# Three attention mixers, feed-forward, mLSTM and dilated attention over 512 tokens

A Trainium2 kernel in Tile, and a series of changes to it. Each change is traced through the code, then its result is given.

The kernel carries 512 tokens through a three-branch mixer, a feed-forward block, an mLSTM layer and dilated attention, with the projections' operands split into a high and a low part that `mm3` multiplies on the tensor engine. Weight units of 1024 columns are fetched from `W` by `pre` and handed out by `w`. Projections such as `fm_g` accumulate into one-bank PSUM tiles, yield halfway and again after their evacuation; `weave` runs such a fill for as many steps as the attention code in `main` yields. Vector, scalar and GpSimd instructions evacuate, normalise and gate the results in SBUF. Dependencies follow from the order in which the code issues reads and writes of each tile, so the step counts of `main` and the fill decide whether a tile is written before it is read.

## The inputs

The reference program's inputs, by name, type and shape:

~~~text
x: float32 [1, 512, 1024]
mem: float32 [1, 256, 1024]
rel_bias: float32 [32, 8]
g_mix_pre: float32 [1, 1024]
w_in: float32 [1, 1024, 7240]
b_gate: float32 [1, 3072]
g_mem: float32 [1, 1024]
w_mem_kv: float32 [1, 1024, 1024]
w_up_a: float32 [1, 512, 1024]
w_up_b: float32 [1, 512, 1024]
w_up_c: float32 [1, 512, 1024]
w_out: float32 [1, 1024, 1024]
g_mix_post: float32 [1, 1024]
g_ffn_pre: float32 [1, 1024]
w_ffn_in: float32 [1, 1024, 5632]
w_ffn_out: float32 [1, 2816, 1024]
g_ffn_post: float32 [1, 1024]
p_2: float32 [2, 1, 512, 256]
norm_a_2: float32 [1, 1024]
w_in_a_2: float32 [1, 1024, 4104]
conv_a_2: float32 [1, 4, 1024]
b_gate_a_2: float32 [1, 8]
hnorm_a_2: float32 [1, 1024]
w_out_a_2: float32 [1, 1024, 1024]
norm_kv_2: float32 [1024]
w_kv_2: float32 [1024, 1024]
knorm_2: float32 [128]
norm_b_2: float32 [1, 1024]
w_in_b_2: float32 [1, 1024, 2048]
qnorm_b_2: float32 [1, 128]
w_out_b_2: float32 [1, 512, 1024]
ple_norm_2: float32 [2, 1024]
w_ple_gate_2: float32 [2, 1024, 1024]
w_ple_2: float32 [2, 256, 1024]
~~~

## The kernel

This version passes the check below. Parts that the changes do not touch are left out, as marked.

~~~python
import math
from contextlib import ExitStack
import numpy as np
import concourse.bass as bass
import concourse.tile as tile
from concourse import mybir
from concourse import bass_isa
F32 = mybir.dt.float32
F32R = mybir.dt.float32r
BF = mybir.dt.bfloat16
AF = mybir.ActivationFunctionType
OP = mybir.AluOpType
PSUM = bass.MemoryType.PSUM
RMAX = bass_isa.ReduceOp.max
T = 512
EPS = 1e-6
NEG = -1e30
SENT = -3e38
EXPLN, SIGM, SILU = "natural_log_exp_and_others", "sigmoid_and_others", "silu_and_others"
LOWEST = -1e38
VEC = {}
_o = 0
# ... lines 23 to 28 left out
NV = _o
CST = {n: 128 * i for i, n in enumerate(
    ["ident", "ones", "stickneg", "chunkneg", "causneg"])}
NCST = 128 * len(CST)
TOFF = [0, 512, 1024, 896]
TW = [512, 384, 256, 128]
QOFF = [896, 1024, 512, 0]
# ... lines 36 to 63 left out
class K:
# ... lines 65 to 71 left out
    def pool(s, name, bufs=1, space=None, ctx=None):
        kw = {"space": space} if space is not None else {}
        return (ctx or s.ctx).enter_context(s.tc.tile_pool(name=name, bufs=bufs, **kw))
    def mark(s, name):
        pass
    def table(s, name):
# ... lines 78 to 84 left out
    def after(s, i, j):
        s.tc.add_manual_dep(i.ins, j.ins.name, mybir.DependencyInfo(
            mybir.DependencyClass.NoSync, mybir.DependencyReason.DATA), reason="table set")
    def act(s, out, in_, func, **kw):
        i = s.nc.scalar.activation(out, in_, func, **kw)
        s.after(i, s.fence)
        s.since.append(i)
    def mm(s, out, l, r, start=False, stop=False):
        s.nc.tensor.matmul(out, l, r, start=start, stop=stop, skip_group_check=True)
    def mm3(s, out, l, r, start=False, stop=False):
        s.mm(out, l[0], r[0], start=start)
        s.mm(out, l[0], r[1])
        s.mm(out, l[1], r[0], stop=stop)
    def pre(s, *spec):
# ... lines 99 to 101 left out
        if u < 2:
            s.wbuf = s.wraw.tile([128, 2, 1024], F32, name="wraw")
            nc.sync.dma_start(s.wbuf[:, 0, :], s.A["W"][u])
            raw = s.wbuf[:, 0, :]
        else:
            if u % 2 == 0:
                s.wbuf = s.wraw.tile([128, 2, 1024], F32, name="wraw")
                nc.sync.dma_start(s.wbuf, s.A["W"][u:u + 2].rearrange("u p c -> p u c"))
            raw = s.wbuf[:, u % 2, :]
        hi = s.whp.tile([128, 1024], F32R, name="wh")
        lo = s.wlp.tile([128, 1024], F32R, name="wl")
# ... lines 113 to 123 left out
    def w(s, *spec):
        if spec not in s.ready:
            s.pre(*spec)
        return s.ready.pop(spec)
    def blk(s, u, b, m=128):
        return (u[0][:, b * m:(b + 1) * m], u[1][:, b * m:(b + 1) * m])
    def fm_g(s, spec, xs, evac, n=T, m=128):
        u = s.w(*spec)
        ps = s.dps.tile([128, T], F32, name="dps")
        for k in range(8):
            s.mm3(ps[:m, :n], s.blk(u, k, m), (xs[0][:, k, :n], xs[1][:, k, :n]), k == 0, k == 7)
            if k == 3:
                yield
        evac(ps)
        yield
    def fm(s, *args, **kw):
        for _ in s.fm_g(*args, **kw):
            pass
    def fm4_g(s, wname, c0s, xs, evac, nk=8, mid=None, banks=None):
        with ExitStack() as c:
# ... lines 144 to 146 left out
            else:
                pp = s.pool("fm4", 4, PSUM, ctx=c)
                pss = [pp.tile([128, T], F32, name="fm4") for _ in range(4)]
# ... lines 150 to 160 left out
            for m in range(4):
                evac(m, pss[m])
    def fm4(s, *args, **kw):
        s.drain(s.fm4_g(*args, **kw))
    @staticmethod
# ... lines 166 to 171 left out
    @staticmethod
    def weave(main, fill):
        for n in main:
            for _ in range(n):
                next(fill, None)
    @staticmethod
    def drain(g):
        for _ in g:
            pass
    def split(s, hi, lo, src, scale=None):
        nc = s.nc
        if scale is None:
            nc.scalar.activation(hi, src, AF.Copy)
            nc.vector.tensor_tensor(lo, src, hi.bitcast(F32), op=OP.subtract)
        else:
            nc.scalar.activation(hi, src, AF.Copy, scale=scale)
            nc.vector.scalar_tensor_tensor(lo, src, scale, hi.bitcast(F32), op0=OP.mult, op1=OP.subtract)
# ... lines 189 to 192 left out
    def ssq(s, src, n=T):
        nc = s.nc
        with ExitStack() as c:
            sqp = s.pool("sq", 2, ctx=c)
            acc = None
            for j in range(4):
                sq = sqp.tile([128, 2, T], F32, name="sq")[:, :, :n]
                nc.scalar.activation(sq, src[:, 2 * j:2 * j + 2, :n], AF.Square)
                if acc is None:
                    acc = sq
                else:
                    nc.vector.tensor_tensor(acc, acc, sq, op=OP.add)
            S = s.tmp.tile([128, T], F32, name="t512")[:, :n]
            nc.vector.tensor_tensor(S, acc[:, 0, :], acc[:, 1, :], op=OP.add)
        return S
    def rstd(s, src, n=T, D=1024, bcp=None, cols=True):
        return s.rstd_from(s.ssq(src, n), n, D, bcp, cols)
    def rstd_g(s, S, n, D, bcp=None, cols=True):
        nc = s.nc
        nt = n // 128
        ps = s.aps.tile([128, T], F32, name="aps")
        bc = (bcp or s.bcp).tile([128, T], F32, name="bc")
# ... lines 215 to 222 left out
        v = s.small.tile([128, 4], F32, name="rv")
        nc.vector.tensor_scalar(v[:, :nt], ps[:, :nt], 1.0 / D, EPS, op0=OP.mult, op1=OP.add)
        cl = (bcp or s.bcp).tile([128, 4], F32, name="cols")
        nc.gpsimd.tensor_tensor(cl[:, :nt], v[:, :nt], s.mhalf[:, :nt], op=OP.pow)
        yield
        ps2 = s.aps.tile([128, T], F32, name="aps")
# ... lines 229 to 232 left out
        return bc, cl
    def rstd_from(s, *args, **kw):
        g = s.rstd_g(*args, **kw)
        try:
# ... lines 237 to 254 left out
    def setup(s):
# ... lines 256 to 269 left out
        s.pw = [dr.tile([128, 8, T], F32, name="pw%d" % l) for l in range(2)]
        s.xs = (xsp.tile([128, 8, T], F32R, name="xh"), xsp.tile([128, 8, T], F32R, name="xl"))
        s.h = hp.tile([128, 8, T], F32, name="h")
        s.vecs = s.const.tile([128, NV], F32, name="vecs")
        s.csts = s.const.tile([128, NCST], F32, name="csts")
        s.mhalf = s.const.tile([128, 4], F32, name="mhalf")
        nc.gpsimd.memset(s.mhalf, -0.5)
        s.epsc = s.const.tile([128, 1], F32, name="epsc")
        nc.gpsimd.memset(s.epsc, EPS)
        s.identb = s.const.tile([128, 128], BF, name="identb")
        s.sticknegb = s.const.tile([128, 128], BF, name="sticknegb")
        s.chunknegb = s.const.tile([128, 128], BF, name="chunknegb")
    def mixers(s):
        nc, A = s.nc, s.A
        with ExitStack() as ph:
# ... lines 285 to 308 left out
            if s.dbg: s.dbg("merged", s.merged)
            s.mark("wout")
            for k in range(8):
                s.split(s.xs[0][:, k], s.xs[1][:, k], s.merged[:, k])
            for k in range(8):
                nc.sync.dma_start(s.h[:, k, :], A["x"][:, k, :])
            r = s.gp.tile([128, 8, T], F32, name="G")
            S = [None]
            s.fm4("w_out", [128 * m for m in range(4)], s.xs, lambda m, ps: s.post_ev(r, S, m, ps))
            for m in range(4, 8):
                s.fm(("fm", "w_out", 128 * m, 128), s.xs, lambda ps: s.post_ev(r, S, m, ps))
            s.ple_proj(0, lambda: s.post_norm(r, S, "g_mix_post"))
        if s.dbg: s.dbg("x1", s.h)
    def post_ev(s, r, S, m, ps, prev=None):
        nc = s.nc
        if prev is None:
            nc.scalar.activation(r[:, m], ps, AF.Copy)
        else:
            nc.vector.tensor_tensor(r[:, m], ps, prev, op=OP.add)
        if S[0] is None:
            S[0] = s.bcp.tile([128, T], F32, name="bc")
            nc.scalar.activation(S[0], r[:, m], AF.Square)
        else:
            t = s.tmp.tile([128, T], F32, name="t512")
            nc.scalar.activation(t, r[:, m], AF.Square)
            nc.vector.tensor_tensor(S[0], S[0], t, op=OP.add)
    def post_norm(s, r, S, g):
        nc = s.nc
        s.mark("postnorm")
        bc, _ = s.rstd_from(S[0], T, 1024, cols=False)
        for k in range(8):
            t = s.tmp.tile([128, T], F32, name="t512")
            nc.vector.scalar_tensor_tensor(t, r[:, k], s.vec(g, k), bc, op0=OP.mult, op1=OP.mult)
            nc.gpsimd.tensor_tensor(s.h[:, k], s.h[:, k], t, op=OP.add)
    def gates_g(s, b, G):
        nc = s.nc
        for m in range(8):
            yield from s.fm_g(("fm", "w_in", 4168 + 1024 * b + 128 * m, 128), s.xs,
                              lambda ps: nc.vector.tensor_tensor(G[:, m], ps, s.bc, op=OP.mult))
    def gates_sigmoid(s, b, G):
        s.table(SIGM)
        for m in range(8):
            s.act(G[:, m], G[:, m], AF.Sigmoid, bias=s.vec("b_gate", 8 * b + m))
        s.table(EXPLN)
    def up(s, wname, yh, yl, G, first):
        nc = s.nc
        s.mark("up")
        for j in range(4):
            u = s.w("rows", wname, j)
            for mm in range(2):
                m = 2 * j + mm
                ps = s.dps.tile([128, T], F32, name="dps")
                for k in range(4):
                    s.mm3(ps, s.blk(u, 4 * mm + k), (yh[:, k], yl[:, k]), k == 0, k == 3)
                if first:
                    nc.vector.tensor_tensor(s.merged[:, m], ps, G[:, m], op=OP.mult)
                else:
                    t = s.tmp.tile([128, T], F32, name="t512")
                    nc.vector.tensor_tensor(t, ps, G[:, m], op=OP.mult)
                    nc.gpsimd.tensor_tensor(s.merged[:, m], s.merged[:, m], t, op=OP.add)
    def ynew(s):
        return (s.yp.tile([128, 4, T], F32R, name="yh"), s.yp.tile([128, 4, T], F32R, name="yl"))
    def tokmajor_g(s, xs, wspecs, evac, ntt=4):
        with ExitStack() as c:
            pp = s.pool("vps", ntt, PSUM, ctx=c)
            pss = [pp.tile([128, T], F32, name="vps") for _ in range(ntt)]
            for kk in range(4):
                u = s.w(*wspecs, kk)
                for k2 in range(2):
                    k = 2 * kk + k2
                    w = (u[0][:, 512 * k2:512 * k2 + 512], u[1][:, 512 * k2:512 * k2 + 512])
                    for t in range(ntt):
                        x = (xs[0][:, k, 128 * t:128 * t + 128], xs[1][:, k, 128 * t:128 * t + 128])
                        s.mm3(pss[t], x, w, k == 0, k == 7)
                    yield
            for t in range(ntt):
                evac(t, pss[t])
    def stack(s, S, src):
        nc = s.nc
# ... lines 388 to 399 left out
    def dsa_mem(s, x, iqc):
        nc, A = s.nc, s.A
        ip = s.idxp
        s.mark("index")
        s.pool_share = 0.5
        s.score = [None] + [ip.tile([128, 128 * (t + 1)], F32, name="score%d" % t) for t in (1, 2, 3)]
        s.maskb = [s.chunknegb] + [ip.tile([128, 128 * (t + 1)], BF, name="mask%d" % t) for t in (1, 2, 3)]
        with ExitStack() as br:
            mp = s.pool("mem", 1, ctx=br)
            mkT = mp.tile([128, 4, 256], F32, name="mkT")
            mv = mp.tile([128, 2, T], F32, name="mv")
            cq = mp.tile([128, 4, T], F32, name="cq")
            mstat = {}
            with ExitStack() as c:
                wk = s.pool("iw", 2, ctx=c)
                one = s.pool("iw1", 1, ctx=c)
                iqs = [one.tile([128, T], F32R, name="iqs%d" % h) for h in range(8)]
                def ev(m, ps):
                    q = wk.tile([128, T], F32, name="q")
                    nc.vector.tensor_tensor(q, ps, s.bc, op=OP.mult)
                    s.stack(iqs[2 * m:2 * m + 2], q)
                def mid():
                    s.bc, s.cols = yield from s.rstd_g(S, T, 1024)
                S = s.ssq(x)
                s.fm4("w_in", iqc, s.xs, ev, mid=mid)
                ikh = one.tile([128, T], F32R, name="ikh")
                ikl = one.tile([128, T], F32R, name="ikl")
                iw = one.tile([128, 32], F32, name="iw")
                iwT = one.tile([8, T], F32, name="iwT")
                def ev(ps):
                    k32 = wk.tile([128, T], F32, name="q")
                    nc.vector.tensor_tensor(k32[0:64], ps[0:64], s.bc[0:64], op=OP.mult)
                    nc.vector.tensor_tensor(k32[64:128], ps[0:64], s.bc[0:64], op=OP.mult)
                    s.split(ikh, ikl, k32)
                    nc.vector.scalar_tensor_tensor(iwT, ps[64:72], 8 ** -0.5, s.bc[64:72], op0=OP.mult, op1=OP.mult)
                s.fm(("fm", "w_in", 2048, 72), s.xs, ev, m=72)
                mh, ml = s.ynew()
                mh = mh.rearrange("p a (b n) -> p (a b) n", b=2)
                ml = ml.rearrange("p a (b n) -> p (a b) n", b=2)
                mem = s.gp.tile([128, 8, T], F32, name="G")[:, :, :256]
                nc.sync.dma_start(mem, A["mem"])
                s.xsplit(mem, "g_mem", 256, to=(mh, ml))
                Sm = s.ssq(mem, 256)
                def mem_g():
                    s.mark("mem")
                    def ev(t, ps):
                        nc.scalar.activation(mv[:, t], ps, AF.Copy, scale=mstat["c"][:, t:t + 1])
                    def mid():
                        mstat["b"], mstat["c"] = yield from s.rstd_g(Sm, 256, 1024, bcp=mp)
                    yield from s.with_mid(s.tokmajor_g((mh, ml), ("tm", "w_mem_kv", 512), ev, 2), mid)
                    for h in range(4):
                        yield from s.fm_g(("fm", "w_mem_kv", 128 * h, 128), (mh, ml),
                                          lambda ps: nc.vector.tensor_tensor(mkT[:, h], ps[:, :256],
                                                                             mstat["b"][:, :256], op=OP.mult), 256)
                    for h in range(4):
                        yield from s.fm_g(("fm", "w_in", 3656 + 128 * h, 128), s.xs,
                                          lambda ps: nc.vector.tensor_tensor(cq[:, h], ps, s.bc, op=OP.mult))
                def score_g():
                    pt = s.aps.tile([128, T], F32, name="aps")
                    for t in range(4):
                        nc.tensor.transpose(pt[:, 8 * t:8 * t + 8], iwT[:, 128 * t:128 * t + 128],
                                            s.cst("ident")[0:8, 0:8])
                    nc.vector.tensor_copy(iw, pt[:, :32])
                    for h in range(8):
                        for t in (3, 2, 1):
                            n = 128 * (t + 1)
                            sp = sps.tile([128, T], F32, name="sps")
                            l = iqs[h][:, 128 * t:128 * t + 128]
                            s.mm(sp[:, :n], l, ikh[:, :n], start=True)
                            s.mm(sp[:, :n], l, ikl[:, :n], stop=True)
                            r = wk.tile([128, T], F32, name="r")
                            nc.scalar.activation(r[:, :n], sp[:, :n], AF.Relu, scale=0.125)
                            w = iw[:, 8 * t + h:8 * t + h + 1]
                            if h == 0:
                                nc.vector.tensor_scalar(s.score[t], r[:, :n], w, None, op0=OP.mult)
                            else:
                                nc.vector.scalar_tensor_tensor(s.score[t], r[:, :n], w, s.score[t],
                                                               op0=OP.mult, op1=OP.add)
                        yield 2
                sps = s.pool("sps", 2, PSUM, ctx=c)
                fill = mem_g()
                next(fill)
                next(fill)
                s.weave(score_g(), fill)
                s.drain(fill)
                if s.dbg: s.dbg("score3", s.score[3])
            s.mark("mem")
            yh, yl = s.ynew()
            G = s.gp.tile([128, 8, T], F32, name="G")
            with ExitStack() as c:
# ... lines 490 to 492 left out
                sc = 128 ** -0.5
                st = {}
                def logits(h):
                    z = wk.tile([128, 2, T], F32, name="z")
                    for m in range(2):
                        zp = zps.tile([128, T], F32, name="zps")
                        s.mm(zp, mkT[:, h, 128 * m:128 * m + 128], cq[:, h], True, True)
                        nc.scalar.activation(z[:, m], zp, AF.Copy)
                    mx = wk.tile([128, T], F32, name="mx")
                    nc.vector.tensor_tensor(mx, z[:, 0], z[:, 1], op=OP.max)
                    mb = wk.tile([128, T], F32, name="mb")
                    nc.gpsimd.partition_all_reduce(mb, mx, 128, RMAX)
                    for m in range(2):
                        nc.vector.tensor_tensor(z[:, m], z[:, m], mb, op=OP.subtract)
                    s.act(z, z, AF.Exp, scale=sc)
                    es = wk.tile([128, T], F32, name="es")
                    nc.gpsimd.tensor_tensor(es, z[:, 0], z[:, 1], op=OP.add)
                    st[h] = z, es
                def values(h):
                    e, es = st.pop(h)
                    op = ops.tile([128, T], F32, name="ops")
                    for m in range(2):
                        s.mm(op, mv[:, m, 128 * h:128 * h + 128], e[:, m], m == 0, m == 1)
                    dp = ops.tile([128, T], F32, name="ops")
                    s.mm(dp, s.cst("ones"), es, True, True)
                    rd = s.tmp.tile([128, T], F32, name="t512")
                    s.act(rd, dp, AF.Ln)
                    s.act(rd, rd, AF.Exp, scale=-1.0)
                    y = s.y32.tile([128, T], F32, name="y32")
                    nc.vector.tensor_tensor(y, op, rd, op=OP.mult)
                    if s.dbg: s.dbg("attC%d" % h, y)
                    s.split(yh[:, h], yl[:, h], y)
                def main():
                    for h in range(4):
                        logits(h)
                        yield 3
                        if h:
                            values(h - 1)
                    yield 3
                    values(3)
                fill = s.gates_g(2, G)
                s.weave(main(), fill)
                s.drain(fill)
        s.yC, s.GC = (yh, yl), G
    def dsa_topk(s):
        nc = s.nc
        for t in (1, 2, 3):
# ... lines 540 to 542 left out
            for it in range(16):
                m8 = s.small.tile([128, 8], F32, name="m8")
# ... lines 545 to 547 left out
    def stick_branch(s, br):
        nc = s.nc
        s.mark("stick")
        s.pool_share, s.hi_dve = 0.5, True
        vp = s.pool("bv", 1, ctx=br)
        v = vp.tile([128, 4, T], F32, name="v")
        keep = vp.tile([128, 1280], BF, name="keep")
        nc.gpsimd.memset(keep, 1.0)
        for c in (0, 256, 384, 768):
            nc.gpsimd.memset(keep[:, c:c + 1], 0.0)
        s.drain(s.tokmajor_g(s.xs, ("tm", "w_in", 3144),
                             lambda t, ps: nc.scalar.activation(v[:, t], ps, AF.Copy, scale=s.cols[:, t:t + 1])))
        s.gates_sigmoid(2, s.GC)
        s.up("w_up_c", s.yC[0], s.yC[1], s.GC, True)
        s.mark("stick")
# ... lines 563 to 567 left out
        yh, yl = s.ynew()
        G = s.gp.tile([128, 8, T], F32, name="G")
        pairs, st, ys = {}, {}, {}
        def proj(j):
            QS = [pr.tile([128, T], F32R, name="QS%d" % i) for i in range(2)]
            KH = pr.tile([128, 2, T], F32R, name="KH")
            KL = pr.tile([128, 2, T], F32R, name="KL")
            pairs[j] = QS, KH, KL
            def evq(ps):
                q = s.tmp.tile([128, T], F32, name="t512")
                nc.vector.scalar_tensor_tensor(q, ps, 0.125, s.bc, op0=OP.mult, op1=OP.mult)
                s.stack(QS, q)
            def evk(ps):
                k = s.tmp.tile([128, T], F32, name="t512")
                nc.vector.tensor_tensor(k, ps, s.bc, op=OP.mult)
                s.dup(KH, KL, k)
            yield from s.fm_g(("fm", "w_in", 2120 + 128 * j, 128), s.xs, evq)
            yield from s.fm_g(("fm", "w_in", 2632 + 128 * j, 128), s.xs, evk)
        def logits(h):
            j, hh = divmod(h, 2)
            QS, KH, KL = pairs[j]
            zt = zpp.tile([128, 3 * T], F32, name="z")
            z = zt[:, :1280]
            for t in (3, 2, 0, 1):
                n = 128 * (t + 1)
                o = zt[:, QOFF[t]:QOFF[t] + n]
                q = QS[hh][:, 128 * t:128 * t + 128]
                s.mm(o, q, KH[:, hh, :n], start=t != 0)
                s.mm(o, q, KL[:, hh, :n])
                s.mm(o[:, n - 128:], s.sticknegb, s.identb, stop=True)
            e = wk.tile([128, 1280], F32, name="e")
            nc.scalar.activation(e, z, AF.Abs)
            s.act(e, e, AF.Exp, scale=-1.0)
            s.act(e, e, AF.Ln, bias=1.0)
            nc.vector.scalar_tensor_tensor(e, z, 0.0, e, op0=OP.max, op1=OP.add)
            c = wk.tile([128, 1280], F32, name="c")
            nc.vector.tensor_tensor_scan(c[:, ::-1], keep, e[:, ::-1], 0.0, op0=OP.mult, op1=OP.add)
            nc.vector.tensor_tensor(c, z, c, op=OP.subtract)
            s.act(c, c, AF.Exp)
            st[h] = c
        def transp(h):
            a = st[h]
            aT = w1.tile([128, 1280], F32, name="aT")
            for lo, n, ii, pool in ((0, 512, (0,), s.aps), (512, 512, (1, 3), s.dps), (1024, 256, (2,), s.dps)):
                ps = pool.tile([128, T], F32, name=("aps" if pool is s.aps else "dps"))
# ... lines 613 to 617 left out
                nc.scalar.activation(aT[:, lo:lo + n], ps[:, :n], AF.Copy)
            st[h] = aT
        def values(h):
            j, hh = divmod(h, 2)
            a = st.pop(h)
            o = ops.tile([128, T], F32, name="o")
            for i in range(4):
                s.mm(o[:, 128 * i:], v[:, i, 128 * j:128 * j + 128], a[:, TOFF[i]:TOFF[i] + TW[i]], i == 0, i == 3)
            if hh == 0:
                ys[j] = s.y32.tile([128, T], F32, name="y32")
            r = slice(64 * hh, 64 * hh + 64)
            nc.scalar.activation(ys[j][r], o[r], AF.Copy)
            if hh:
                if s.dbg: s.dbg("attB%d" % j, ys[j])
                s.split(yh[:, j], yl[:, j], ys[j])
        def main():
            for h in range(8):
                logits(h)
                yield 2
                if h:
                    transp(h - 1)
                yield 1
                if h:
                    values(h - 1)
                yield h % 2
            yield 2
            transp(7)
            yield 1
            values(7)
        def fill():
            g = s.gates_g(1, G)
            for j in range(1, 4):
                yield from proj(j)
                for _ in range(4):
                    yield next(g)
            yield from g
        s.drain(proj(0))
        f = fill()
        next(f)
        next(f)
        s.weave(main(), f)
        s.drain(f)
        s.yB, s.GB = (yh, yl), G
    def dsa_branch(s, br):
        nc, A = s.nc, s.A
        s.mark("dsa")
        s.pool_share, s.hi_dve = 0.5, False
        vp = s.pool("av", 1, ctx=br)
        v = vp.tile([128, 4, 4, 192], F32, name="v")
        nc.gpsimd.memset(v[:, :, :, 64:128], 1.0)
        def ev(t, ps):
            p4 = ps.rearrange("p (a b c) -> p a b c", a=4, b=2)
            for b in range(2):
                nc.scalar.activation(v[:, t, :, 128 * b:128 * b + 64], p4[:, :, b, :], AF.Copy,
                                     scale=s.cols[:, t:t + 1])
        s.drain(s.tokmajor_g(s.xs, ("tm", "w_in", 1024), ev))
        s.gates_sigmoid(1, s.GB)
        s.up("w_up_b", s.yB[0], s.yB[1], s.GB, False)
        s.mark("dsa")
# ... lines 677 to 681 left out
        yh, yl = s.ynew()
        G = s.gp.tile([128, 8, T], F32, name="G")
        pairs, st, ys = {}, {}, {}
        def proj(j):
            KS = [pr.tile([128, T], F32R, name="KS%d" % i) for i in range(2)]
            QH = pr.tile([128, 2, T], F32R, name="QH")
            QL = pr.tile([128, 2, T], F32R, name="QL")
            pairs[j] = KS, QH, QL
            def evq(ps):
                q = s.tmp.tile([128, T], F32, name="t512")
                nc.vector.tensor_tensor(q, ps, s.bc, op=OP.mult)
                s.dup(QH, QL, q)
            def evk(ps):
                k = s.tmp.tile([128, T], F32, name="t512")
                nc.vector.tensor_tensor(k, ps, s.bc, op=OP.mult)
                s.stack(KS, k)
            yield from s.fm_g(("fm", "w_in", 128 * j, 128), s.xs, evq)
            yield from s.fm_g(("fm", "w_in", 512 + 128 * j, 128), s.xs, evk)
        def logits(h):
            j, hh = divmod(h, 2)
            KS, QH, QL = pairs[j]
            strip = wk.tile([128, T], F32, name="strip")
            nc.sync.dma_start(strip, A["relb"][h])
            zt = zpp.tile([128, 3 * T], F32, name="z")
            for i in (0, 1, 3, 2):
                zi = zt[:, TOFF[i]:TOFF[i] + TW[i]]
                k = KS[hh][:, 128 * i:128 * i + 128]
                s.mm(zi, k, QH[:, hh, 128 * i:], start=i != 3)
                s.mm(zi, k, QL[:, hh, 128 * i:])
                for t in range(i, 4):
                    s.mm(zi[:, 128 * (t - i):128 * (t - i) + 128],
                         s.maskb[t][:, 128 * i:128 * i + 128] if t else s.chunknegb, s.identb, stop=t == 3)
            l = wk.tile([128, 1280], F32, name="l")
            for i in range(4):
                sl = slice(TOFF[i], TOFF[i] + TW[i])
                nc.vector.scalar_tensor_tensor(l[:, sl], zt[:, sl], 0.125, strip[:, :TW[i]],
                                               op0=OP.mult, op1=OP.add)
            mx = w1.tile([128, T], F32, name="mx")
            nc.vector.tensor_copy(mx[:, :128], l[:, :128])
            nc.vector.tensor_tensor(mx[:, 128:], l[:, 128:512], l[:, 512:896], op=OP.max)
            nc.vector.tensor_tensor(mx[:, 256:], mx[:, 256:], l[:, 1024:1280], op=OP.max)
            nc.vector.tensor_tensor(mx[:, 384:], mx[:, 384:], l[:, 896:1024], op=OP.max)
            mb = wk.tile([128, T], F32, name="mb")
            nc.gpsimd.partition_all_reduce(mb, mx, 128, RMAX)
            for i in range(4):
                sl = slice(TOFF[i], TOFF[i] + TW[i])
                nc.vector.tensor_tensor(l[:, sl], l[:, sl], mb[:, 128 * i:], op=OP.subtract)
            s.act(l, l, AF.Exp)
            st[h] = l
        def values(h):
            j, hh = divmod(h, 2)
            a = st.pop(h)
            o = ops.tile([128, T], F32, name="o")
            for i in range(4):
                s.mm(o[:, 128 * i:], v[:, i, j, 64 * hh:64 * hh + 128], a[:, TOFF[i]:TOFF[i] + TW[i]],
                     i == 0, i == 3)
            if hh == 0:
                ys[j] = s.y32.tile([128, T], F32, name="y32")
            r, d = slice(64 * hh, 64 * hh + 64), slice(64 - 64 * hh, 128 - 64 * hh)
            rd = s.tmp.tile([128, T], F32, name="t512")
            s.act(rd[r], o[d], AF.Ln)
            s.act(rd[r], rd[r], AF.Exp, scale=-1.0)
            nc.vector.tensor_tensor(ys[j][r], o[r], rd[r], op=OP.mult)
            if hh:
                if s.dbg: s.dbg("attA%d" % j, ys[j])
                s.split(yh[:, j], yl[:, j], ys[j])
        def main():
            for h in range(8):
                logits(h)
                yield 3
                if h:
                    values(h - 1)
            yield 4
            values(7)
        def fill():
            g = s.gates_g(0, G)
            for j in range(1, 4):
                yield from proj(j)
                for _ in range(2):
                    yield next(g)
            yield from g
        s.drain(proj(0))
        f = fill()
        next(f)
        s.weave(main(), f)
        s.drain(f)
        s.gates_sigmoid(0, G)
        s.up("w_up_a", yh, yl, G, False)
        s.pool_share = 0.0
    def ffn(s):
        nc = s.nc
        s.mark("ffn")
        xs = s.xs
        with ExitStack() as ph:
# ... lines 776 to 778 left out
            s.xsplit(s.h, "g_ffn_pre")
            st = {}
            def mid():
                S = s.ssq(s.h)
                yield
                st["bc"] = (yield from s.rstd_g(S, T, 1024, cols=False))[0]
                s.table(SILU)
            r = rp.tile([128, 8, T], F32, name="r")
            S = [None]
            def gate(pg):
                g = wk.tile([128, T], F32, name="g")
                nc.vector.tensor_tensor(g, pg, st["bc"], op=OP.mult)
                s.act(g, g, AF.Silu)
                nc.gpsimd.tensor_tensor(g, g, st["bc"], op=OP.mult)
                return g
            for half in range(2):
                fh = fp.tile([128, 11, T], F32R, name="fh")
                fl = fp.tile([128, 11, T], F32R, name="fl")
                def act(i, g, pu):
                    f = wk.tile([128, T], F32, name="f")
                    nc.vector.tensor_tensor(f, pu, g, op=OP.mult)
                    s.split(fh[:, i], fl[:, i], f)
                i0 = 0
                gs = {}
                if half == 0:
                    def ev(m, ps):
                        if m < 2:
                            gs[m] = gate(ps)
                        else:
                            act(m - 2, gs[m - 2], ps)
                    s.fm4("w_ffn_in", [0, 128, 2816, 2944], xs, ev, mid=mid)
                    i0 = 2
                for i in range(i0, 11):
                    m = 11 * half + i
                    def evg(ps):
                        gs[i] = gate(ps)
                    s.fm(("fm", "w_ffn_in", 128 * m, 128), xs, evg)
                    s.fm(("fm", "w_ffn_in", 2816 + 128 * m, 128), xs, lambda ps: act(i, gs[i], ps))
                u = None
                for m in range(8):
                    ps = s.dps.tile([128, T], F32, name="dps")
                    for k in range(11):
                        b = 11 * m + k
                        if b % 8 == 0:
                            u = s.w("ffo", half, b // 8)
                        s.mm3(ps, s.blk(u, b % 8), (fh[:, k], fl[:, k]), k == 0, k == 10)
                    if half == 0:
                        nc.scalar.activation(r[:, m], ps, AF.Copy)
# ... lines 827 to 831 left out
    def mlstm(s):
# ... lines 833 to 835 left out
        S = s.ssq(s.h)
        with ExitStack() as ph:
# ... lines 838 to 842 left out
            qk = qp.tile([128, 8, T], F32, name="qk")
            v = qp.tile([128, 4, 1024], F32, name="v")
            nM = qp.tile([4, T], F32, name="M4")
            en = qp.tile([4, T], F32, name="en4")
            uc = qp.tile([128, 16], F32, name="uc")
            with ExitStack() as c3:
                cp = s.pool("cb", 2, ctx=c3)
                cb = [cp.tile([128, T + 4], F32, name="cb") for _ in range(2)]
# ... lines 851 to 863 left out
                ig, fg, e, one4, b, u = [gp.tile([4, T], F32, name="g%d" % i) for i in range(6)]
# ... lines 865 to 883 left out
                pt = s.aps.tile([128, T], F32, name="aps")
# ... lines 885 to 894 left out
            o = qp.tile([128, 8, T], F32, name="o")
            z = qp.tile([128, 8, T], F32, name="z")
# ... lines 897 to 903 left out
            with ExitStack() as c2:
# ... lines 905 to 908 left out
                def decay(h):
                    Mb = w2.tile([128, 2, T], F32, name="Mb")
                    for r, src in enumerate((nM, en)):
                        row = wk.tile([1, T], F32, name="row")
                        nc.sync.dma_start(row, src[h:h + 1])
                        nc.gpsimd.partition_broadcast(Mb[:, r], row)
                    E = w2.tile([128, 1280], F32, name="E")
                    for i in range(4):
                        uci = uc[:, 4 * i + h:4 * i + h + 1]
                        dg = w2.tile([128, 128], F32, name="dg")
# ... lines 919 to 923 left out
                def weights(h):
                    E, Mb = hs[h]
                    zt = zpp.tile([128, 4 * T], F32, name="z")
# ... lines 927 to 930 left out
                    ws = w2.tile([128, T], F32, name="ws")
# ... lines 932 to 936 left out
                def values(h):
                    E = hs[h][0]
                    for d in range(2):
                        nm = s.dps.tile([128, T], F32, name="dps")
                        for i in range(4):
                            s.mm(nm[:, 128 * i:], v[:, i, 256 * h + 128 * d:256 * h + 128 * d + 128],
                                 E[:, TOFF[i]:TOFF[i] + TW[i]], i == 0, i == 3)
                        nc.vector.tensor_tensor(o[:, 2 * h + d], nm, o[:, 2 * h + d], op=OP.mult)
                def norm(h):
                    _, ws, Mb = hs[h]
                    dn = s.aps.tile([128, T], F32, name="aps")
                    s.mm(dn, s.cst("ones"), ws, True, True)
                    rd = wk.tile([128, T], F32, name="rd")
# ... lines 950 to 952 left out
                    sq = wk.tile([128, 2, T], F32, name="sq")
# ... lines 954 to 956 left out
                    Sh = s.tmp.tile([128, T], F32, name="t512")
# ... lines 958 to 970 left out
                def main():
                    decay(0)
                    for h in range(3):
                        weights(h)
                        decay(h + 1)
                        yield 1
                        values(h)
                        yield 2
                        norm(h)
                        if h:
                            s.drain(head_norm(h - 1))
                        yield 2
                    weights(3)
                    s.table(SILU)
                    finish(range(4))
                    yield 1
                    values(3)
                    g = head_norm(2)
                    next(g)
                    norm(3)
                    next(out)
                    s.drain(g)
                    finish((4, 5))
                    next(out)
                    next(out)
                    g = head_norm(3)
                    next(out)
                    next(g)
                    next(out)
                    s.drain(g)
                    finish((6, 7))
                    s.drain(out)
                def ev(m, ps):
                    nc.vector.tensor_tensor(s.h[:, m], ps, s.h[:, m], op=OP.add)
                def fill():
                    for m in range(8):
                        yield from s.fm_g(("fm2", "w_in_a_2", 3072 + 128 * m, 128), xs,
                                          lambda ps: nc.vector.tensor_tensor(z[:, m], ps, bc, op=OP.mult))
                out = s.fm4_g("w_out_a_2", [128 * m for m in range(4)], xs, ev,
                              banks=lambda: zpp.tile([128, 4 * T], F32, name="z"))
# ... lines 1011 to 1015 left out
    def ple_proj(s, l, between):
        nc, A = s.nc, s.A
        s.mark("plep")
        with ExitStack() as ph:
            pp = s.pool("plep", 1, ctx=ph)
            wk = s.pool("pleo", 2, ctx=ph)
            praw = pp.tile([128, 2, T], F32, name="praw")
            nc.sync.dma_start(praw, A["p"][l])
            ph_ = pp.tile([128, 2, T], F32R, name="ph")
            pl_ = pp.tile([128, 2, T], F32R, name="pl")
            s.split(ph_, pl_, praw)
            for g in range(2):
                u = s.w("plew", l, g)
                for mm in range(4):
                    m = 4 * g + mm
                    ps = s.dps.tile([128, T], F32, name="dps")
                    for k in range(2):
                        s.mm3(ps, s.blk(u, 2 * mm + k), (ph_[:, k], pl_[:, k]), k == 0, k == 1)
                    t = wk.tile([128, T], F32, name="pwo")
# ... lines 1035 to 1038 left out
    def ple(s, l):
        nc, A = s.nc, s.A
        s.mark("ple%d" % l)
        with ExitStack() as ph:
            pp = s.pool("ple", 1, ctx=ph)
            wk = s.pool("plew", 3, ctx=ph)
            pw = pp.tile([128, 8, T], F32, name="pw")
            nc.sync.dma_start(pw, s.pw[l])
            xs = (pp.tile([128, 8, T], F32R, name="xh"), pp.tile([128, 8, T], F32R, name="xl"))
            s.xsplit(s.h, "ple_norm%d" % l, to=xs)
            S = s.ssq(s.h)
# ... lines 1050 to 1053 left out
            def ev(m, ps):
                g = wk.tile([128, T], F32, name="g")
# ... lines 1056 to 1067 left out
    def dilated(s):
# ... lines 1069 to 1072 left out
        S = s.ssq(s.h)
        with ExitStack() as ph:
            kp = s.pool("dk", 1, ctx=ph)
            late = kp.tile([128, 1536], F32, name="late")
# ... lines 1077 to 1079 left out
            kT = kp.tile([128, 4, T], F32, name="kT")
            kTp = kp.tile([128, 4, T], F32, name="kTp")
            v = kp.tile([128, 4, T], F32, name="v")
            vq = kp.tile([128, 4, T], F32, name="vq")
            zsb = kp.tile([128, 4, T], F32, name="zs")
            y32 = kp.tile([128, 4, T], F32, name="y32")
            st = {}
            todo = []
            def rope(ps, g, dst, dstp, x, sq):
                nc.vector.tensor_tensor(x, ps, st["bc"], op=OP.mult)
                nc.scalar.activation(sq, x, AF.Square)
                def rest():
                    a = s.aps.tile([128, T], F32, name="aps")
                    s.mm(a, s.cst("ones"), sq, True, True)
                    r = s.tmp.tile([128, T], F32, name="t512")
# ... lines 1095 to 1115 left out
            with ExitStack() as c:
                kq = s.pool("kq", 4, ctx=c)
                s.fm4("w_kv_2", [128 * h for h in range(4)], xs, lambda h, ps: rope(
                    ps, "knorm", kT[:, h], kTp[:, h].rearrange("p (c a) -> p c a", c=4), kT[:, h],
                    kq.tile([128, T], F32, name="sq")), mid=mid)
# ... lines 1121 to 1135 left out
            def qev(h, g, ps):
                x, sq = w2.tile([128, T], F32, name="rx"), s.tmp.tile([128, T], F32, name="t512")
                if g == 0:
                    qt[h] = (w2.tile([128, T], F32, name="q1"), w2.tile([128, 4, 2, 128], F32, name="q23"))
# ... lines 1140 to 1149 left out
            def z_g(m):
                n = 0
                for _ in s.fm_g(("fm2", "w_in_b_2", 1536 + 128 * m, 128), xs,
# ... lines 1153 to 1156 left out
                    yield
            def fill():
                for h in range(1, 4):
                    for g in range(3):
                        yield from q_g(h, g)
                    if h == 2:
                        yield from z_g(0)
                for m in range(1, 4):
                    yield from z_g(m)
# ... lines 1166 to 1170 left out
            def logits(h):
                q1, q23 = qt[h]
                zt = zpp.tile([128, 4 * T], F32, name="z")
# ... lines 1174 to 1180 left out
                l = w2.tile([128, 4 * T], F32, name="l")
# ... lines 1182 to 1190 left out
                mx = wk.tile([128, T], F32, name="mx")
# ... lines 1192 to 1195 left out
                mb = wk.tile([128, T], F32, name="mb")
# ... lines 1197 to 1205 left out
                a23 = wk.tile([128, T], F32, name="a23")
                nc.gpsimd.tensor_tensor(a23.rearrange("p (c a) -> p c a", c=4), lc[:, :, 0], lc[:, :, 1], op=OP.add)
                ws = w2.tile([128, T], F32, name="ws")
# ... lines 1209 to 1213 left out
            def values(h):
                a, a23, ws = hs.pop(h)
                ot = s.dps.tile([128, T], F32, name="dps")
                hsl = slice(128 * h, 128 * h + 128)
                for i in range(4):
                    n = 256 if i < 3 else 128
                    s.mm(ot[:, 128 * i:128 * i + n], v[:, i, hsl], a[:, 256 * i:256 * i + n], i == 0, i == 3)
                oc = s.dps.tile([128, T], F32, name="dps")
                for c in range(4):
                    s.mm(oc[:, 128 * c:128 * c + 128], vq[:, c, hsl], a23[:, 128 * c:128 * c + 128], c == 0, c == 3)
                dn = s.aps.tile([128, T], F32, name="aps")
                s.mm(dn, s.cst("ones"), ws, True, True)
                t = s.tmp.tile([128, T], F32, name="t512")
                nc.scalar.activation(t.rearrange("p (a c) -> p c a", c=4),
                                     oc.rearrange("p (c a) -> p c a", c=4), AF.Copy)
                nc.vector.tensor_tensor(t, ot, t, op=OP.add)
                rd = s.tmp.tile([128, T], F32, name="t512")
                s.act(rd, dn, AF.Ln)
                s.act(rd, rd, AF.Exp, scale=-1.0)
                nc.vector.tensor_tensor(y32[:, h], t, rd, op=OP.mult)
            def main():
                yield 3
                flush()
                yield 1
                for h in range(4):
                    flush()
                    logits(h)
                    yield 3
                    if h:
                        values(h - 1)
                    yield 2
                    flush()
                    yield 1
                s.table(SILU)
                for h in range(4):
                    s.act(zsb[:, h], zsb[:, h], AF.Silu)
                s.table(EXPLN)
                for h in range(3):
                    finish(h)
                out = s.fm4_g("w_out_b_2", [128 * m for m in range(4)], xs, ev, nk=4, banks=lambda: zpp.tile(
                    [128, 4 * T], F32, name="z"))
                next(out)
                next(out)
                values(3)
                finish(3)
                next(out)
                s.drain(out)
# ... lines 1261 to 1268 left out
            for j in (2, 3):
                u = s.w("rows2", "w_out_b_2", j)
                for mm in range(2):
                    m = 2 * j + mm
                    ps = s.dps.tile([128, T], F32, name="dps")
# ... lines 1274 to 1318 left out
N_UNITS = 242
def host_arrays(inp, order):
# ... lines 1321 to 1343 left out
    W = np.zeros((N_UNITS, 128, 1024), np.float32)
# ... lines 1345 to 1349 left out
SHAPES = {"W": (N_UNITS, 128, 1024), "x": (128, 8, T), "mem": (128, 8, 256), "vec": (128, NV), "cst": (128, NCST),
# ... lines 1351 to 1357 left out
def kernel(**inputs):
# ... lines 1359 to 1363 left out
    A = {n: nc.dram_tensor("in_" + n, sh, F32, kind="ExternalInput").ap() for n, sh in SHAPES.items()}
    A["out"] = nc.dram_tensor("out_0", (128, 8, T), F32, kind="ExternalOutput").ap()
# ... lines 1366 to 1372 left out
~~~

## The check

Each version is built for the chip and then run in the instruction-level simulator with its race detector on. The run must end, and the outputs must be finite and agree with the reference within bounds. A version can fail by a data race (a PSUM bank conflict among them), a semaphore race, a deadlock, NaN or inf, wrong values, a read of memory that it has not written, or a refusal by the build. The simulator fills memory that was never written with NaN and refuses most reads of bytes that still belong to an earlier tile. Tile gives a tile its slot at its first write; tiles of one tag take their slots in the order in which the code first writes them, while other ready work may be reordered; a deadlock over slots is found when the kernel is built.

## Change 1, to the kernel above

~~~diff
--- before.py
+++ after.py
@@ -440,6 +440,9 @@
                 nc.sync.dma_start(mem, A["mem"])
                 s.xsplit(mem, "g_mem", 256, to=(mh, ml))
                 Sm = s.ssq(mem, 256)
+                def cq_g(h):
+                    return s.fm_g(("fm", "w_in", 3656 + 128 * h, 128), s.xs,
+                                  lambda ps: nc.vector.tensor_tensor(cq[:, h], ps, s.bc, op=OP.mult))
                 def mem_g():
                     s.mark("mem")
                     def ev(t, ps):
@@ -451,9 +454,8 @@
                         yield from s.fm_g(("fm", "w_mem_kv", 128 * h, 128), (mh, ml),
                                           lambda ps: nc.vector.tensor_tensor(mkT[:, h], ps[:, :256],
                                                                              mstat["b"][:, :256], op=OP.mult), 256)
-                    for h in range(4):
-                        yield from s.fm_g(("fm", "w_in", 3656 + 128 * h, 128), s.xs,
-                                          lambda ps: nc.vector.tensor_tensor(cq[:, h], ps, s.bc, op=OP.mult))
+                    yield from cq_g(0)
+                    yield from cq_g(1)
                 def score_g():
                     pt = s.aps.tile([128, T], F32, name="aps")
                     for t in range(4):
@@ -475,7 +477,8 @@
                             else:
                                 nc.vector.scalar_tensor_tensor(s.score[t], r[:, :n], w, s.score[t],
                                                                op0=OP.mult, op1=OP.add)
-                        yield 2
+                            if t < 3:
+                                yield 1
                 sps = s.pool("sps", 2, PSUM, ctx=c)
                 fill = mem_g()
                 next(fill)
@@ -525,12 +528,16 @@
                 def main():
                     for h in range(4):
                         logits(h)
-                        yield 3
+                        yield 4
                         if h:
                             values(h - 1)
-                    yield 3
+                    yield 4
                     values(3)
-                fill = s.gates_g(2, G)
+                def fill_g():
+                    yield from cq_g(2)
+                    yield from cq_g(3)
+                    yield from s.gates_g(2, G)
+                fill = fill_g()
                 s.weave(main(), fill)
                 s.drain(fill)
         s.yC, s.GC = (yh, yl), G
@@ -558,15 +565,11 @@
         s.drain(s.tokmajor_g(s.xs, ("tm", "w_in", 3144),
                              lambda t, ps: nc.scalar.activation(v[:, t], ps, AF.Copy, scale=s.cols[:, t:t + 1])))
         s.gates_sigmoid(2, s.GC)
-        s.up("w_up_c", s.yC[0], s.yC[1], s.GC, True)
-        s.mark("stick")
         pr = s.pool("bp", 2, ctx=br)
         wk = s.pool("bw", 2, ctx=br)
         w1 = s.pool("bw1", 1, ctx=br)
         zpp = s.pool("zps", 1, PSUM, ctx=br)
         ops = s.pool("ops", 1, PSUM, ctx=br)
-        yh, yl = s.ynew()
-        G = s.gp.tile([128, 8, T], F32, name="G")
         pairs, st, ys = {}, {}, {}
         def proj(j):
             QS = [pr.tile([128, T], F32R, name="QS%d" % i) for i in range(2)]
@@ -639,8 +642,7 @@
                 yield 1
                 if h:
                     values(h - 1)
-                yield h % 2
-            yield 2
+            yield 4
             transp(7)
             yield 1
             values(7)
@@ -648,13 +650,15 @@
             g = s.gates_g(1, G)
             for j in range(1, 4):
                 yield from proj(j)
-                for _ in range(4):
+                for _ in range(4 if j < 2 else 2):
                     yield next(g)
             yield from g
         s.drain(proj(0))
+        s.up("w_up_c", s.yC[0], s.yC[1], s.GC, True)
+        s.mark("stick")
+        yh, yl = s.ynew()
+        G = s.gp.tile([128, 8, T], F32, name="G")
         f = fill()
-        next(f)
-        next(f)
         s.weave(main(), f)
         s.drain(f)
         s.yB, s.GB = (yh, yl), G
@@ -672,15 +676,11 @@
                                      scale=s.cols[:, t:t + 1])
         s.drain(s.tokmajor_g(s.xs, ("tm", "w_in", 1024), ev))
         s.gates_sigmoid(1, s.GB)
-        s.up("w_up_b", s.yB[0], s.yB[1], s.GB, False)
-        s.mark("dsa")
         pr = s.pool("ap", 2, ctx=br)
         wk = s.pool("aw", 2, ctx=br)
         w1 = s.pool("aw1", 1, ctx=br)
         zpp = s.pool("zps", 1, PSUM, ctx=br)
         ops = s.pool("ops", 1, PSUM, ctx=br)
-        yh, yl = s.ynew()
-        G = s.gp.tile([128, 8, T], F32, name="G")
         pairs, st, ys = {}, {}, {}
         def proj(j):
             KS = [pr.tile([128, T], F32R, name="KS%d" % i) for i in range(2)]
@@ -761,8 +761,11 @@
                     yield next(g)
             yield from g
         s.drain(proj(0))
+        s.up("w_up_b", s.yB[0], s.yB[1], s.GB, False)
+        s.mark("dsa")
+        yh, yl = s.ynew()
+        G = s.gp.tile([128, 8, T], F32, name="G")
         f = fill()
-        next(f)
         s.weave(main(), f)
         s.drain(f)
         s.gates_sigmoid(0, G)
~~~

The change defers cross-query heads 2 and 3 to the attention fill, runs `up` for `w_up_c` and `w_up_b` after `proj(0)`, and repaces the interleaving. Two things are to be checked: whether `cq[:, 2]` and `cq[:, 3]` are written before `logits(2)` and `logits(3)` read them, and whether each `proj(j)` in both branches has written its `pairs[j]` tiles before `logits(2 * j)`.

`cq_g(h)` returns an `fm_g`, which yields after `k == 3` and again after `evac(ps)`, so a head of `cq` takes two steps and is written in the second. `main` issues `logits(0)` and then `yield 4`, which `weave` turns into four steps of `fill_g`: two for `cq_g(2)`, two for `cq_g(3)`. Both heads are written before `logits(1)`, and `cq` lies in `mp`, opened on `br`, which is still open.

A `proj(j)` holds two `fm_g`, four steps, and `proj(0)` is drained first. In `stick_branch` each head of `main` spends 2 + 1 steps, so `logits(2)`, `logits(4)` and `logits(6)` follow steps 6, 12 and 18. The fill ends `proj(1)` at 4, `proj(2)` at 4 + 4 + 4 = 12 and `proj(3)` at 12 + 2 + 4 = 18. In `dsa_branch` three steps a head give 6, 12 and 18 against 4, 10 and 16.

In both branches `up` issues its reads of the old y and G tiles before the new `yh`, `yl` and `G` are requested.

Verdict: it passes the check.

Result: the version passed the check.

## Change 2, on top of change 1

~~~diff
--- before.py
+++ after.py
@@ -353,13 +353,21 @@
     def up(s, wname, yh, yl, G, first):
         nc = s.nc
         s.mark("up")
+        us, pss = {}, {}
+        def prods(m, ks):
+            if m // 2 not in us:
+                us[m // 2] = s.w("rows", wname, m // 2)
+            if m not in pss:
+                pss[m] = s.dps.tile([128, T], F32, name="dps")
+            for k in ks:
+                s.mm3(pss[m], s.blk(us[m // 2], 4 * (m % 2) + k), (yh[:, k], yl[:, k]), k == 0, k == 3)
+        for m in range(3):
+            prods(m, range(3))
         for j in range(4):
-            u = s.w("rows", wname, j)
             for mm in range(2):
                 m = 2 * j + mm
-                ps = s.dps.tile([128, T], F32, name="dps")
-                for k in range(4):
-                    s.mm3(ps, s.blk(u, 4 * mm + k), (yh[:, k], yl[:, k]), k == 0, k == 3)
+                prods(m, (3,) if m < 3 else range(4))
+                ps = pss[m]
                 if first:
                     nc.vector.tensor_tensor(s.merged[:, m], ps, G[:, m], op=OP.mult)
                 else:
~~~

The change makes `up` issue the first three k-products of outputs 0, 1 and 2 ahead, then finish each output in order with its evacuation. Two things are to be checked: whether the `dps` pool can hold three open accumulations at once, and whether the `wh` and `wl` tiles of `us[0]` and `us[1]` stay live until the last product that reads them.

A `dps` tile is `[128, T]` in F32, 512 × 4 = 2048 bytes per partition, one whole bank. The Trainium skill's page on PSUM states that the first matmul of a group clears the written-bits of its whole bank in the quadrants it writes. Each open group has its own bank, so `k == 0` of outputs 1 and 2 leaves output 0's partial sum alone, and `k == 3` adds to it. Slots go out at first writes. `dps` has three slots, enough for `pss[0]`, `pss[1]` and `pss[2]` together, so `pss[2]` can wait only for an earlier tile, whose matmuls are all written before it. No circle closes with three slots.

`us[0]` is last read by `prods(1, (3,))` and `us[1]` by `prods(3, range(4))`. A tile is released only after all its accessors, so neither is overwritten early. `wh` and `wl` have three slots each, so `us[0]` and `us[1]` can be live together and `us[1]` need not wait for the bytes of `us[0]`.

Verdict: it passes the check.

Result: the version passed the check.

## Change 3, on top of change 2

~~~diff
--- before.py
+++ after.py
@@ -658,7 +658,7 @@
             g = s.gates_g(1, G)
             for j in range(1, 4):
                 yield from proj(j)
-                for _ in range(4 if j < 2 else 2):
+                for _ in range(4):
                     yield next(g)
             yield from g
         s.drain(proj(0))
~~~

The change makes the fill of `stick_branch` issue four gate steps after every `proj(j)`, where it issued two after `proj(2)` and `proj(3)`. Two things are to be checked: whether `QS`, `KH` and `KL` of `pairs[3]` are all written before `logits(6)` reads them, and whether `proj(2)` has completed before `logits(4)`.

`main` in `stick_branch` runs `logits(h)`, `yield 2` and `yield 1`, three fill steps a head, so eighteen steps precede `logits(6)`. A `proj(j)` is two `fm_g` of two steps each: `evq` runs in its second step, `evk` in its fourth. The fill spends 4 + 4 steps on `proj(1)` and gates and 4 + 4 on `proj(2)` and gates, sixteen in all. Step 17 enters `pairs[3]`, step 18 writes its `QS` through `s.stack(QS, q)`, and `s.dup(KH, KL, k)` belongs to step 20.

`logits(6)` stands between steps 18 and 19. It finds `pairs[3]` and hands `KH[:, hh, :n]` to `s.mm` while that tile has no write issued. `pr` has two buffers and this is the fourth `KH`, so the bytes read are those of an earlier pair's `KH`, and the read is ordered after no write of its own tile.

`logits(4)` follows twelve steps, and 4 + 4 + 4 = 12 completes `proj(2)`, so that place holds. The keys of pair 3 are read too early.

Verdict: it reads memory that it has not written, or goes out of bounds.

Result: the version read memory that it had not written, or went out of bounds.

~~~text
RuntimeError: Attempt to read data for sbuf tensor KH_2197 (id: 264) accessed memory that's potentially conflicting with
  - KH_1705 (line 584, 
~~~

## Change 4, on top of change 2

~~~diff
--- before.py
+++ after.py
@@ -689,6 +689,8 @@
         w1 = s.pool("aw1", 1, ctx=br)
         zpp = s.pool("zps", 1, PSUM, ctx=br)
         ops = s.pool("ops", 1, PSUM, ctx=br)
+        yh, yl = s.ynew()
+        G = s.gp.tile([128, 8, T], F32, name="G")
         pairs, st, ys = {}, {}, {}
         def proj(j):
             KS = [pr.tile([128, T], F32R, name="KS%d" % i) for i in range(2)]
@@ -769,11 +771,8 @@
                     yield next(g)
             yield from g
         s.drain(proj(0))
-        s.up("w_up_b", s.yB[0], s.yB[1], s.GB, False)
-        s.mark("dsa")
-        yh, yl = s.ynew()
-        G = s.gp.tile([128, 8, T], F32, name="G")
         f = fill()
+        next(f)
         s.weave(main(), f)
         s.drain(f)
         s.gates_sigmoid(0, G)
~~~

The change allocates `yh`, `yl` and `G` earlier in `dsa_branch`, removes the `up` call for `w_up_b`, and advances the fill one step before weaving. Two things are to be checked: whether `s.merged` receives the projection of `s.yB` gated by `s.GB`, and whether each `proj(j)` writes `KS`, `QH` and `QL` before `logits(2 * j)` reads them.

`up` with `first` true writes `s.merged[:, m]` outright, and with `first` false it adds the gated product to what is there. `stick_branch` makes the first kind of call for `w_up_c`, and the end of `dsa_branch` makes the second kind for `w_up_a`. The call between them, `s.up("w_up_b", s.yB[0], s.yB[1], s.GB, False)`, is deleted. `s.gates_sigmoid(1, s.GB)` still computes the gate, and `s.yB` still holds the stick-breaking attention result, but their product never enters `s.merged`. The sum holds two branches of three.

The fill takes one step before `weave`, and `main` takes three a head, so `logits(2)`, `logits(4)` and `logits(6)` follow steps 7, 13 and 19. `proj(1)` ends at step 4, `proj(2)` at 4 + 2 + 4 = 10 and `proj(3)` at 16, so every `KS`, `QH` and `QL` is written in time.

`mixers` splits `s.merged` into `s.xs` and projects it with `w_out`, so the missing branch reaches `s.h` and every layer after it. The output is finite arithmetic on the wrong sum.

Verdict: it gives wrong values.

Result: the version gave wrong values.

~~~text
output 0 (1, 512, 1024): relative error 7.270e-01 (under 2e-2 is asked for); farthest at (0, 474, 870): -154.37106323242188 for 93.73519897460938
~~~

## Change 5, to the kernel above

~~~diff
--- before.py
+++ after.py
@@ -440,6 +440,9 @@
                 nc.sync.dma_start(mem, A["mem"])
                 s.xsplit(mem, "g_mem", 256, to=(mh, ml))
                 Sm = s.ssq(mem, 256)
+                def cq_g(h):
+                    return s.fm_g(("fm", "w_in", 3656 + 128 * h, 128), s.xs,
+                                  lambda ps: nc.vector.tensor_tensor(cq[:, h], ps, s.bc, op=OP.mult))
                 def mem_g():
                     s.mark("mem")
                     def ev(t, ps):
@@ -451,9 +454,8 @@
                         yield from s.fm_g(("fm", "w_mem_kv", 128 * h, 128), (mh, ml),
                                           lambda ps: nc.vector.tensor_tensor(mkT[:, h], ps[:, :256],
                                                                              mstat["b"][:, :256], op=OP.mult), 256)
-                    for h in range(4):
-                        yield from s.fm_g(("fm", "w_in", 3656 + 128 * h, 128), s.xs,
-                                          lambda ps: nc.vector.tensor_tensor(cq[:, h], ps, s.bc, op=OP.mult))
+                    yield from cq_g(0)
+                    yield from cq_g(1)
                 def score_g():
                     pt = s.aps.tile([128, T], F32, name="aps")
                     for t in range(4):
~~~

The change factors the cross-query projection into `cq_g` and has `mem_g` call it for heads 0 and 1 in place of a loop over four heads. Two things are to be checked: whether `cq[:, 2]` and `cq[:, 3]` are written before `logits(2)` and `logits(3)` read them, and whether the weight units requested through `s.w` still match the layout of `W`.

`cq` is one tile `[128, 4, T]` in F32, 8192 bytes per partition, and head `h` owns 2048 of them. Its writer is the evacuation in `cq_g(h)`, a vector multiply into `cq[:, h]`. `mem_g` now runs `yield from cq_g(0)` and `yield from cq_g(1)`, which write bytes 0 to 4095. The fill of the attention loop is still `s.gates_g(2, G)`, whose evacuations go to `G`. `main` loops `h` over 0 to 3, and `logits(h)` passes `cq[:, h]` to `s.mm` as the moving operand. At `h = 2`, `m = 0`, that is bytes 4096 to 6143, which have had no write.

The two dropped heads take two weight requests with them. `pre` serves an odd `u` above 1 from the pair fetched for the even one before it, and dropping an even number keeps that pairing. The units are not what decides.

`logits(0)` and `logits(1)` read written heads. `logits(2)` is the first to read the unwritten half of `cq`, and its matmul cannot have valid input.

Verdict: it reads memory that it has not written, or goes out of bounds.

Result: the version read memory that it had not written, or went out of bounds.

~~~text
RuntimeError: Attempt to read data for sbuf tensor cq_165 (id: 27) accessed memory that's uninitialized
~~~

## Change 6, on top of change 2

~~~diff
--- before.py
+++ after.py
@@ -350,7 +350,9 @@
         for m in range(8):
             s.act(G[:, m], G[:, m], AF.Sigmoid, bias=s.vec("b_gate", 8 * b + m))
         s.table(EXPLN)
-    def up(s, wname, yh, yl, G, first):
+    def up(s, *args):
+        s.drain(s.up_g(*args))
+    def up_g(s, wname, yh, yl, G, first):
         nc = s.nc
         s.mark("up")
         us, pss = {}, {}
@@ -374,6 +376,7 @@
                     t = s.tmp.tile([128, T], F32, name="t512")
                     nc.vector.tensor_tensor(t, ps, G[:, m], op=OP.mult)
                     nc.gpsimd.tensor_tensor(s.merged[:, m], s.merged[:, m], t, op=OP.add)
+                yield
     def ynew(s):
         return (s.yp.tile([128, 4, T], F32R, name="yh"), s.yp.tile([128, 4, T], F32R, name="yl"))
     def tokmajor_g(s, xs, wspecs, evac, ntt=4):
@@ -427,8 +430,9 @@
                     nc.vector.tensor_tensor(q, ps, s.bc, op=OP.mult)
                     s.stack(iqs[2 * m:2 * m + 2], q)
                 def mid():
+                    S = s.ssq(x)
+                    yield
                     s.bc, s.cols = yield from s.rstd_g(S, T, 1024)
-                S = s.ssq(x)
                 s.fm4("w_in", iqc, s.xs, ev, mid=mid)
                 ikh = one.tile([128, T], F32R, name="ikh")
                 ikl = one.tile([128, T], F32R, name="ikl")
@@ -640,7 +644,7 @@
             nc.scalar.activation(ys[j][r], o[r], AF.Copy)
             if hh:
                 if s.dbg: s.dbg("attB%d" % j, ys[j])
-                s.split(yh[:, j], yl[:, j], ys[j])
+                s.split(s.yB[0][:, j], s.yB[1][:, j], ys[j])
         def main():
             for h in range(8):
                 logits(h)
@@ -650,26 +654,31 @@
                 yield 1
                 if h:
                     values(h - 1)
+                else:
+                    yield 1
             yield 4
             transp(7)
             yield 1
             values(7)
         def fill():
-            g = s.gates_g(1, G)
             for j in range(1, 4):
                 yield from proj(j)
-                for _ in range(4 if j < 2 else 2):
-                    yield next(g)
+                if j == 1:
+                    yield from u
+                    s.yB, s.GB = s.ynew(), s.gp.tile([128, 8, T], F32, name="G")
+                    g = s.gates_g(1, s.GB)
+                if j == 2:
+                    for _ in range(2):
+                        yield next(g)
             yield from g
         s.drain(proj(0))
-        s.up("w_up_c", s.yC[0], s.yC[1], s.GC, True)
+        u = s.up_g("w_up_c", s.yC[0], s.yC[1], s.GC, True)
+        for _ in range(6):
+            next(u)
         s.mark("stick")
-        yh, yl = s.ynew()
-        G = s.gp.tile([128, 8, T], F32, name="G")
         f = fill()
         s.weave(main(), f)
         s.drain(f)
-        s.yB, s.GB = (yh, yl), G
     def dsa_branch(s, br):
         nc, A = s.nc, s.A
         s.mark("dsa")
@@ -752,7 +761,7 @@
             nc.vector.tensor_tensor(ys[j][r], o[r], rd[r], op=OP.mult)
             if hh:
                 if s.dbg: s.dbg("attA%d" % j, ys[j])
-                s.split(yh[:, j], yl[:, j], ys[j])
+                s.split(st["y"][0][:, j], st["y"][1][:, j], ys[j])
         def main():
             for h in range(8):
                 logits(h)
@@ -762,22 +771,25 @@
             yield 4
             values(7)
         def fill():
-            g = s.gates_g(0, G)
-            for j in range(1, 4):
-                yield from proj(j)
-                for _ in range(2):
-                    yield next(g)
+            yield from proj(1)
+            yield from u
+            st["y"], st["G"] = s.ynew(), s.gp.tile([128, 8, T], F32, name="G")
+            g = s.gates_g(0, st["G"])
+            yield from proj(2)
+            for _ in range(2):
+                yield next(g)
+            yield from proj(3)
             yield from g
         s.drain(proj(0))
-        s.up("w_up_b", s.yB[0], s.yB[1], s.GB, False)
+        u = s.up_g("w_up_b", s.yB[0], s.yB[1], s.GB, False)
+        for _ in range(6):
+            next(u)
         s.mark("dsa")
-        yh, yl = s.ynew()
-        G = s.gp.tile([128, 8, T], F32, name="G")
         f = fill()
         s.weave(main(), f)
         s.drain(f)
-        s.gates_sigmoid(0, G)
-        s.up("w_up_a", yh, yl, G, False)
+        s.gates_sigmoid(0, st["G"])
+        s.up("w_up_a", *st["y"], st["G"], False)
         s.pool_share = 0.0
     def ffn(s):
         nc = s.nc
~~~

The change turns `up` into generator `up_g`, finishes its last outputs inside both branches' fills, allocates the new y and G tiles there, and moves `ssq(x)` into `mid`. Two things are to be checked: whether `s.yB` and `st["y"]` name the new tiles before `values(1)` splits into them, and whether each `proj(j)` completes before `logits(2 * j)`.

`up_g` yields once per output, eight times, and six `next(u)` leave outputs 6 and 7. In both fills `proj(1)` takes steps 1 to 4 and `yield from u` steps 5 and 6; step 7 exhausts `u`, binds the new y and G tiles and enters `proj(2)`. In `stick_branch` head 0 costs 2 + 1 + 1 steps and later heads three, so `values(1)` follows step 10; in `dsa_branch` it follows step 9. `values(0)` has `hh == 0` and splits nothing. Both names are bound in time, and the old tiles' last reads, in step 6, precede the new tiles' first writes.

`proj(2)` ends at step 10 and, after two gate steps, `proj(3)` at 16. `logits(2)`, `logits(4)` and `logits(6)` follow steps 7, 13 and 19 in `stick_branch` and 6, 12 and 18 in `dsa_branch`, against 4, 10 and 16.

`mid` in `dsa_mem` sets `S` before `rstd_g` takes it. `ffn` passes `s.fm4` a `mid` of this form, and its `gate` needs the value that `mid` sets.

Verdict: it passes the check.

Result: the version passed the check.

## Change 7, on top of change 2

~~~diff
--- before.py
+++ after.py
@@ -536,16 +536,12 @@
                 def main():
                     for h in range(4):
                         logits(h)
-                        yield 4
+                        yield 3
                         if h:
                             values(h - 1)
-                    yield 4
+                    yield 3
                     values(3)
-                def fill_g():
-                    yield from cq_g(2)
-                    yield from cq_g(3)
-                    yield from s.gates_g(2, G)
-                fill = fill_g()
+                fill = s.gates_g(2, G)
                 s.weave(main(), fill)
                 s.drain(fill)
         s.yC, s.GC = (yh, yl), G
@@ -573,6 +569,8 @@
         s.drain(s.tokmajor_g(s.xs, ("tm", "w_in", 3144),
                              lambda t, ps: nc.scalar.activation(v[:, t], ps, AF.Copy, scale=s.cols[:, t:t + 1])))
         s.gates_sigmoid(2, s.GC)
+        s.up("w_up_c", s.yC[0], s.yC[1], s.GC, True)
+        s.mark("stick")
         pr = s.pool("bp", 2, ctx=br)
         wk = s.pool("bw", 2, ctx=br)
         w1 = s.pool("bw1", 1, ctx=br)
~~~

The change makes the memory-attention fill `s.gates_g(2, G)` alone with shorter yields, and adds an `up` call for `w_up_c` before the pools of `stick_branch`, keeping the later one. Two things are to be checked: whether `cq[:, 2]` and `cq[:, 3]` are written before `logits` reads them, and whether the weight units requested through `s.w` stay within `N_UNITS`.

In the version it starts from, `mem_g` calls `cq_g(0)` and `cq_g(1)`, and `fill_g` calls `cq_g(2)` and `cq_g(3)`. The diff deletes `fill_g` and sets `fill = s.gates_g(2, G)`, whose evacuations write `G[:, m]`. `cq` is `[128, 4, T]` in F32, 2048 bytes per head and partition, so bytes 4096 to 8191 lose their writer. `main` still loops over four heads. `logits(2)` passes `cq[:, 2]` to `s.mm(zp, mkT[:, h, 128 * m:128 * m + 128], cq[:, h], True, True)` and reads bytes that were never written; neither the pacing of `yield 3` nor the later `s.drain(fill)` supplies them.

The two dropped heads remove two weight requests, and the added `up` for `w_up_c` makes four more, a net of two. That `up` and the later one both pass `True`, so the second overwrites `s.merged` with the same product. The lines printed do not give the total, so whether it stays within `N_UNITS` cannot be counted here; that concerns how many units are fetched, not whether `cq` is written.

The first read of an unwritten head is in `logits(2)`, in `dsa_mem`, ahead of anything in `stick_branch`.

Verdict: it reads memory that it has not written, or goes out of bounds.

Result: the version read memory that it had not written, or went out of bounds.

~~~text
RuntimeError: Attempt to read data for sbuf tensor cq_165 (id: 27) accessed memory that's uninitialized
~~~
